# A change to a kernel

A Trainium2 kernel in raw Bass. Each change is traced through the code before it is run; then its result is given, and at the end why.

## The inputs

From the reference program:

~~~python
D_MODEL = 2048
BATCH = 1
SEQ = 256
DEPTH = 1
CHUNK = 64
D_HGRN = D_MODEL // 2
HGRN_HEAD_DIM = 128
HGRN_HEADS = D_HGRN // HGRN_HEAD_DIM
D_POOL = D_MODEL - D_HGRN
POOL_WINDOWS = (2, 4, 8, 16)
N_POOL_GROUPS = len(POOL_WINDOWS)
POOL_GROUP_DIM = D_POOL // N_POOL_GROUPS
D_IN = 4 * D_HGRN + D_POOL
D_FF = 5632
RMS_EPS = 1e-6
kernel_name = "hymba_style_hgrn2_pool_macaron_block"
_drawn_inputs = setup_inputs
def setup_inputs(seed: int = 0) -> dict:
    key = jax.random.key(seed)
    ks = jax.random.split(key, 20)
    n = jax.random.normal
    def gain(k, d):
        return 1.0 + 0.02 * n(k, (DEPTH, d), jnp.float32)
    return {
        "x": n(ks[0], (BATCH, SEQ, D_MODEL), jnp.float32),
        "ffn1_pre_g": gain(ks[1], D_MODEL),
        "ffn1_w_gate": n(ks[2], (DEPTH, D_MODEL, D_FF), jnp.float32) * D_MODEL ** -0.5,
        "ffn1_w_up": n(ks[3], (DEPTH, D_MODEL, D_FF), jnp.float32) * D_MODEL ** -0.5,
        "ffn1_w_down": n(ks[4], (DEPTH, D_FF, D_MODEL), jnp.float32) * D_FF ** -0.5,
        "ffn1_post_g": gain(ks[5], D_MODEL),
        "mix_pre_g": gain(ks[6], D_MODEL),
        "w_in": n(ks[7], (DEPTH, D_MODEL, D_IN), jnp.float32) * D_MODEL ** -0.5,
        "hgrn_lb_logits": n(ks[8], (DEPTH + 1, D_HGRN), jnp.float32),
        "hgrn_g_norm": gain(ks[9], HGRN_HEAD_DIM),
        "w_pool": n(ks[10], (DEPTH, N_POOL_GROUPS, POOL_GROUP_DIM, POOL_GROUP_DIM), jnp.float32) * POOL_GROUP_DIM ** -0.5,
        "pool_scale": gain(ks[11], D_POOL),
        "w_out": n(ks[12], (DEPTH, D_MODEL, D_MODEL), jnp.float32) * D_MODEL ** -0.5,
        "mix_post_g": gain(ks[13], D_MODEL),
        "ffn2_pre_g": gain(ks[14], D_MODEL),
        "ffn2_w_gate": n(ks[15], (DEPTH, D_MODEL, D_FF), jnp.float32) * D_MODEL ** -0.5,
        "ffn2_w_up": n(ks[16], (DEPTH, D_MODEL, D_FF), jnp.float32) * D_MODEL ** -0.5,
        "ffn2_w_down": n(ks[17], (DEPTH, D_FF, D_MODEL), jnp.float32) * D_FF ** -0.5,
        "ffn2_post_g": gain(ks[18], D_MODEL),
    }
def setup_inputs(seed=0):
    import zlib
    import numpy as np
    out = dict(_drawn_inputs(seed))
    spreads = {}
    factors = {'ffn1_pre_g': 3.28,
     'ffn1_post_g': 4.731,
     'hgrn_g_norm': 24.148,
     'pool_scale': 18.369,
     'mix_post_g': 10.977,
     'ffn2_pre_g': 18.521,
     'ffn2_post_g': 35.168}
    for name, (base, spread) in spreads.items():
        noise = np.random.default_rng([zlib.crc32(name.encode()), seed]).standard_normal(out[name].shape)
        drawn = base * np.exp(spread * noise) if base else spread * noise
        out[name] = __import__('jax').numpy.asarray(drawn.astype(out[name].dtype))
    for name, factor in factors.items():
        out[name] = (out[name] * factor).astype(out[name].dtype)
    return out
~~~

## The kernel

This version passes the check below. Parts that the changes do not touch are left out, as marked.

~~~python
import concourse.bass as bass
from concourse import mybir
from concourse.alu_op_type import AluOpType as ALU
from contextlib import ExitStack
P = 128
SEQ, D, FF = 256, 2048, 5632
TOK = SEQ // P
KC = D // P
FC = FF // P
NT = 512
FTILES = FF // NT
DN = D // NT
DH = D // 2
HEADS = DH // P
INTILES = 5 * DH // NT
WINDOWS = (2, 4, 8, 16)
WMAX = max(WINDOWS)
EPS = 1e-6
LEVELS = (1, 2, 4, 8, 16, 32, 64)
RING = 8
AHEAD = 5
SPLIT = 4
UNITS = {1: ((0, 0), (0, 1), (1, 0), (1, 1), (0, 2), (1, 2), (0, 3), (1, 3)),
         2: ((0, 0), (1, 0), (0, 1), (1, 1), (0, 2), (1, 2), (0, 3), (1, 3))}
XCOLS = ((0, 256), (256, 512), (512, 1024), (1024, 1536), (1536, 2048))
PAIRS = (0, 1, 2, 3)
PLAIN = 4
DP, DK0 = 5, 8
DORDER = list(range(DK0)) + list(range(DK0 + 2 * DP, FC))
DL = len(DORDER)
DGROUP = ((10, 15, 20, 25, 30), (8, 13, 18, 23, 28))
RORDER = (6, 7, 2, 3, 0, 1, 4, 5)
HORDER = (0, 1, 4, 2, 5, 6, 3, 7, 8, 9, 10)
HPLACE = {5: 4, 8: 5, 11: 6, 14: 3, 16: 7, 19: 8, 23: 9, 27: 10}
NS = len(PAIRS)
UP = 16 + 2 * PLAIN * (FTILES - 1)
NQ = NS * (FTILES - 1)
U1 = 0
D1 = U1 + UP
IN = D1 + 2 * DL
OUT = IN + 8 * INTILES
U2 = OUT + 2 * KC
D2 = U2 + UP
END = D2 + 2 * DL
def slot(g):
    for b, d in ((U1, D1), (U2, D2)):
        if b + 16 <= g < d:
            return (g - b) % 4
        if b <= g < b + 16:
            return ((g - b + 4) % RING if b == U1 else
                    RORDER[g - b] if g < b + 8 else (6, 7, 4, 5, 0, 1, 2, 3)[g - b - 8])
        if d <= g < d + 2 * DL:
            i, p = divmod(g - d, DL)
            if not i and p < 4:
                return (0, 1, 4, 5)[p]
            if i and (p < 2 or p >= DL - 2):
                return 4 + p % 2
            return (p - 2) % 4
    return RORDER[(g - IN) % RING]
LOADS, FREED = [], []
for _g in range(END):
    _same = [i for i in range(_g) if slot(i) == slot(_g)]
    LOADS.append(len(_same) + 1)
    FREED.append(_same[-1] + 1 if _same else 0)
def area(q):
    return (q + 1) % 2
GQ = FTILES - 2
VQ = NQ - GQ
def vector_sums(f, j, s):
    return VQ * f + (s + 1 if j == 1 else NS + (NS - 1) * (j - 2) + s)
T2, T4, T3, T1, B22, B11, B21 = range(7)
G_FFN1, G_MIX, G_FFN2, LB0, LB1, PSC = 0, 16, 32, 48, 56, 64
VROWS = 72
# ... lines 74 to 79 stand in the diff
    f32r = mybir.dt.float32r
    i32 = mybir.dt.int32
    ACT = mybir.ActivationFunctionType
    AX = mybir.AxisListType
    K = 1024
    base = (nc.sbuf_base + 63) // 64 * 64
    def at(name, kib, shape, dt=f32):
        return nc.alloc_sbuf_tensor_at(name, shape, dt, offset=base + int(kib * K))
    raw = at("raw", 0, [P, RING, 1024])
    wlo = at("wlo", 0, [P, RING, 1024], f32r)
    whi = at("whi", 32, [P, RING, 1024], f32r)
    hT = at("hT", 64, [P, FC, SEQ])
    hT_lo = at("hT_lo", 64, [P, FC, SEQ], f32r)
    hT_hi = at("hT_hi", 108, [P, FC, SEQ], f32r)
    sraw = [at("srawA", 16, [P, 7, NT]), at("srawB", 108, [P, 7, NT])]
    slo = [at("sloA", 16, [P, 7, NT], f32r), at("sloB", 108, [P, 7, NT], f32r)]
    shi = [at("shiA", 48, [P, 7, NT], f32r), at("shiB", 122, [P, 7, NT], f32r)]
    xf = at("xf", 88, [P, NS, 2, SEQ])
    Sf = at("Sf", 96, [P, 4, NS, P])
    S_hi = at("S_hi", 136, [P, 3, NS, P], f32r)
    S_lo = at("S_lo", 142, [P, 3, NS, P], f32r)
    U = [at(f"U{n}", kib, [P, NT]) for n, kib in enumerate((148, 150, 30, 62))]
    xT_hi = at("xT_hi", 152, [P, KC, SEQ], f32r)
    xT_lo = at("xT_lo", 168, [P, KC, SEQ], f32r)
    dS_hi = at("dS_hi", 156, [P, 3, DP, P], f32r)
    dSf = at("dSf", 163.5, [P, 3, DP, P])
    dS_lo = at("dS_lo", 163.5, [P, 3, DP, P], f32r)
    DU = [[at(f"DU{i}{n}", kib, [P, NT]) for n, kib in enumerate(kibs)]
          for i, kibs in enumerate(((152, 154, 172, 174), (172, 174, 176, 178)))]
    x = at("x", 184, [P, TOK, D])
    nat = at("nat", 200, [P, TOK, NT])
    ident = at("ident", 204, [P, P])
    vrow = at("vrow", 204.5, [P, P])
    flip = at("flip", 204.5, [P, P])
    vcol = at("vcol", 205, [P, VROWS])
    ss = at("ss", 205.5, [P, 6, TOK, DN])
    ms = at("ms", 205.75, [P, 6, TOK])
    rr = at("rr", 205.875, [P, 6, TOK])
    mhalf = at("mhalf", 206, [P, TOK * HEADS])
    lbt = at("lbt", 206.125, [P, 6, HEADS])
    hss = at("hss", 206.375, [P, TOK, HEADS])
    hms = at("hms", 206.5, [P, TOK, HEADS])
# ... lines 122 to 129 stand in the diff
    vrest = at("vrest", 64, [P, P])
    T = at("T", 64, [P, TOK, HEADS, P])
    pooledT = at("pooledT", 64, [P, HEADS, SEQ])
    u_sb = at("u_sb", 72, [P, TOK, DH])
    qP = at("qP", 80, [P, TOK, HEADS, P])
    osq = at("osq", 80, [P, TOK, DH])
    kP = at("kP", 116, [P, HEADS, P])
    kR = at("kR", 88, [P, TOK, HEADS, P])
    orn = at("orn", 88, [P, TOK, DH])
    v_sb = at("v_sb", 96, [P, TOK, DH])
    mask = at("mask", 104, [P, len(LEVELS), P])
    wp_sb = at("wp_sb", 108, [P, 8, 256])
    S = at("S", 124, [P, HEADS, 3 * P])
    sg = at("sg", 136, [P, TOK, DH])
    band = at("band", 144, [P, len(WINDOWS), SEQ + P])
    gn_sb = at("gn_sb", 150.5, [P, P])
    with ExitStack() as ctx:
        ps = [ctx.enter_context(nc.psum_tensor(f"ps{i}", [P, NT], f32)) for i in range(8)]
        def sem(name):
            return ctx.enter_context(nc.semaphore(name))
        raw_in = [sem(f"raw_in{i}") for i in range(RING)]
        s_in = [sem("s_in_a"), sem("s_in_b")]
        s_t, s_tp, s_hi, s_lo = sem("s_t"), sem("s_tp"), sem("s_hi"), sem("s_lo")
        sf_ok, sfhi_ok, sprep_ok = sem("sf_ok"), sem("sfhi_ok"), sem("sprep_ok")
        p_done, p1_ok, post_ok = sem("p_done"), sem("p1_ok"), sem("post_ok")
        d_in, d_t, d_hi, d_lo = sem("d_in"), sem("d_t"), sem("d_hi"), sem("d_lo")
        dsf_ok, dshi_ok, dslo_ok = sem("dsf_ok"), sem("dshi_ok"), sem("dslo_ok")
        d_done, d_p1, d_post = sem("d_done"), sem("d_p1"), sem("d_post")
        h_ev = sem("h_ev")
        hi_ready, lo_ready = sem("hi_ready"), sem("lo_ready")
        w_used = sem("w_used")
        x_in = [sem(f"x_in{i}") for i in range(len(XCOLS))]
        vec_in, vrest_in, gain_in, mixw_in = sem("vec_in"), sem("vrest_in"), sem("gain_in"), sem("mixw_in")
        ident_ok, flip_ok, consts_ok = sem("ident_ok"), sem("flip_ok"), sem("consts_ok")
        turned_ok, k_ok, kp_ok = sem("turned_ok"), sem("k_ok"), sem("kp_ok")
        vcol_tr, vcol_ok = sem("vcol_tr"), sem("vcol_ok")
        silu_ok, h_ok = sem("silu_ok"), sem("h_ok")
        h_tr, h_hi, h_lo = sem("h_tr"), sem("h_hi"), sem("h_lo")
        y_done, y_free, y_sq = sem("y_done"), sem("y_free"), sem("y_sq")
        ms_ok, r_ok = sem("ms_ok"), sem("r_ok")
        xn_ok, x_sq = sem("xn_ok"), sem("x_sq")
        x_tr, x_hi, x_lo = sem("x_tr"), sem("x_hi"), sem("x_lo")
        u_tr, u_hi, u_lo = sem("u_tr"), sem("u_hi"), sem("u_lo")
        dv, gp = sem("dv"), sem("gp")
        nat_ok, in_tr, in_ev, fk_ok = sem("nat_ok"), sem("in_tr"), sem("in_ev"), sem("fk_ok")
        lb_in, lb_exp = sem("lb_in"), sem("lb_exp")
        lev_ready, lev_done, s_last = sem("lev_ready"), sem("lev_done"), sem("s_last")
        o_done, o_sq, hms_ok, hr_ok, orn_ok = (sem(n) for n in ("o_done", "o_sq", "hms_ok", "hr_ok", "orn_ok"))
        pool_mm, pool_ev, wp_mm, yp_hi, yp_lo = (sem(n) for n in ("pool_mm", "pool_ev", "wp_mm", "yp_hi", "yp_lo"))
        yrec_ok, yr_tr, yr_hi, yr_lo = (sem(n) for n in ("yrec_ok", "yr_tr", "yr_hi", "yr_lo"))
        out_ok = sem("out_ok")
        block = ctx.enter_context(nc.Block())
        in_cols = [DH + NT * t for t in range(2)] + [NT * t for t in range(2)] + \
                  [2 * DH + NT * t for t in range(2)] + [4 * DH + NT * t for t in range(2)] + \
                  [3 * DH + NT * t for t in range(2)]
        out_kc = list(range(KC // 2, KC)) + list(range(KC // 2))
        def flat(ap):
            return ap.rearrange("p a b -> p (a b)")
        @block.sync
        def _(sp):
            def load(g, src):
                if FREED[g]:
                    sp.wait_ge(w_used, FREED[g])
                dst = raw[:, slot(g), :]
                if src.shape[1] == 2:
                    dst = dst.rearrange("p (c f) -> p c f", c=2)
                sp.dma_start(dst, src).then_inc(raw_in[slot(g)], 16)
            def up(b, w):
                f = 0 if b == U1 else 1
                rows = [m[0].rearrange("(c p) f -> p c f", p=P) for m in w]
                def part(m, pair, j):
                    return rows[m][:, 2 * pair:2 * pair + 2, j * NT:(j + 1) * NT]
# ... lines 202 to 215 left out
                            sp.dma_start(sraw[a][:, T1:T1 + 2, :], part(1, PAIRS[s], j)).then_inc(s_in[a], 16)
                for h in range(16):
                    if not f and h in (1, 2, 6, 8):
                        load_x({1: 1, 2: 2, 6: 3, 8: 4}[h])
                    load(b + h, part(h % 2, h // 2, 0))
                    if h == 11:
                        sums(1, 0)
                sums(1, 1)
                for h in range(4):
                    half(1, h)
                for j in range(1, FTILES):
                    half(j, 4)
                    sums(j, 2)
                    half(j, 5)
                    half(j, 6)
                    sums(j, 3)
                    half(j, 7)
                    if j < FTILES - 1:
                        half(j + 1, 0)
                        sums(j + 1, 0)
                        half(j + 1, 1)
                        sums(j + 1, 1)
                        half(j + 1, 2)
                        half(j + 1, 3)
            def out_projection():
                rows = wout_d[0].rearrange("(c p) n -> p c n", p=P)
                for i in range(2):
                    for n in range(KC):
                        load(OUT + KC * i + n, rows[:, out_kc[n], 1024 * i:1024 * (i + 1)])
            def down(f, b, w):
                rows = w[0].rearrange("(c p) n -> p c n", p=P)
                def sums(i, s):
                    if s == 0:
                        sp.wait_ge(w_used, b + DL * i + (2 if i else 4))
                    k = DK0 + 2 * s
                    for t, n, products in ((B11, 2 * i, 2), (T1, 2 * i + 1, 4)):
                        if s:
                            sp.wait_ge(d_done, 7 * (DP * (2 * f + i) + s - 1) + products)
                        sp.dma_start(sraw[0][:, t:t + 2, :], rows[:, k:k + 2, n * NT:(n + 1) * NT]).then_inc(d_in, 16)
                for i in range(2):
                    for n in range(DL):
                        if i == 0 and n == 2:
                            sp.wait_ge(p_done, 7 * NQ * (f + 1))
                        if i == 1 and n == 0:
                            sp.wait_ge(d_done, 7 * DP * (2 * f + 1))
                        if i == 1 and n == DL - 2:
                            sp.wait_ge(d_done, 7 * DP * (2 * f + 2))
                        if n == (6 if i else 8):
                            sums(i, 0)
                        if n - 4 in DGROUP[i][:-1]:
                            sums(i, DGROUP[i].index(n - 4) + 1)
                        load(b + DL * i + n, rows[:, DORDER[n], 1024 * i:1024 * (i + 1)])
            xv = x_d[0].rearrange("(t p) d -> p t d", p=P)
            def load_x(n):
                cols = slice(*XCOLS[n])
                sp.dma_start(x[:, :, cols], xv[:, :, cols]).then_inc(x_in[n], 16)
            sp.dma_start(vrow[0:VEARLY, :], g1pre_d.rearrange("a (c p) -> (a c) p", p=P)).then_inc(vec_in, 16)
            load_x(0)
            up(U1, (w1g_d, w1u_d))
            down(0, D1, w1d_d)
            rows = win_d[0].rearrange("(c p) f -> p c f", p=P)
            for t in range(INTILES):
                for q in range(8):
                    load(IN + 8 * t + q, rows[:, 2 * q:2 * q + 2, in_cols[t]:in_cols[t] + NT])
            out_projection()
# ... lines 281 to 287 stand in the diff
            sp.wait_ge(out_ok, 16 * len(stores))
        @block.gpsimd
        def _(pool):
            count = [0]
            def link(ins):
                count[0] += 1
                ins.then_inc(gp, 1)
                pool.wait_ge(gp, count[0])
            link(nc.gpsimd.memset(ident[:], 0.0))
            nc.gpsimd.affine_select(out=ident[:], in_=ident[:], compare_op=ALU.not_equal, fill=1.0, base=0,
                                    pattern=[[-1, P]], channel_multiplier=1).then_inc(ident_ok, 1)
            link(nc.gpsimd.memset(mhalf[:], -0.5))
            def inv_root(n, k, t0=0, t1=TOK):
                pool.wait_ge(ms_ok, n)
                nc.gpsimd.tensor_tensor(rr[:, k, t0:t1], ms[:, k, t0:t1], mhalf[:, t0:t1], ALU.pow).then_inc(r_ok, 1)
            def load_gain(b, gain):
                pool.wait_ge(w_used, b)
                pool.dma_start(gpost[:], gain[0:1, :].broadcast_to([P, D])).then_inc(gain_in, 16)
            def token_sums(f):
                if f:
                    pool.wait_ge(u_lo, 24)
                else:
                    pool.wait_ge(x_lo, NS)
                link(nc.gpsimd.tensor_tensor(xf[:].rearrange("p n c t -> p (n c) t"), xT_hi[:, 0:2 * NS, :].bitcast(f32),
                                             xT_lo[:, 0:2 * NS, :].bitcast(f32), ALU.add))
                a11, a12, a21, a22 = (xf[:, :, c, t * P:(t + 1) * P] for t in range(TOK) for c in range(2))
                link(nc.gpsimd.tensor_tensor(Sf[:, 0], a21, a22, ALU.add))
                link(nc.gpsimd.tensor_tensor(Sf[:, 1], Sf[:, 0], a11, ALU.subtract))
                link(nc.gpsimd.tensor_tensor(Sf[:, 2], a21, a11, ALU.subtract))
                nc.gpsimd.tensor_tensor(Sf[:, 3], a12, Sf[:, 1], ALU.subtract).then_inc(sf_ok, 1)
            def group_sums(f):
                for j in range(1, FTILES - 1):
                    q = NS * j
                    w = sraw[area(q)]
                    pool.wait_ge(s_in[area(q)], 32 * (NQ // 2 * f + q // 2 + 1))
                    pool.wait_ge(p1_ok, (FTILES - 1) * f + j)
                    link(nc.gpsimd.tensor_tensor(w[:, T3, :], w[:, T1, :], w[:, B22, :], ALU.subtract))
                    link(nc.gpsimd.tensor_tensor(w[:, T1, :], w[:, T1, :], w[:, B11, :], ALU.subtract))
                    link(nc.gpsimd.tensor_tensor(w[:, T2, :], w[:, B22, :], w[:, T1, :], ALU.subtract))
                    nc.gpsimd.tensor_tensor(w[:, T4, :], w[:, B21, :], w[:, T2, :], ALU.subtract).then_inc(s_tp, 1)
            token_sums(0)
            inv_root(1, 0)
            group_sums(0)
            load_gain(D1, g1post_d)
            pool.wait_ge(vcol_tr, 1)
            link(nc.gpsimd.memset(flip[:], 0.0))
            nc.gpsimd.affine_select(out=flip[:], in_=flip[:], compare_op=ALU.not_equal, fill=1.0, base=1 - P,
                                    pattern=[[1, P]], channel_multiplier=1).then_inc(flip_ok, 1)
            inv_root(2, 1, 0, 1)
            inv_root(3, 1, 1, 2)
            pool.wait_ge(w_used, IN)
            pool.dma_start(gn_sb[:], gnorm_d[0:1, :].broadcast_to([P, P])).then_inc(mixw_in, 16)
            pool.dma_start(wp_sb[:], wpool_d[0].rearrange("g (c p) d -> p (g c) d", p=P)).then_inc(mixw_in, 16)
            inv_root(4, 2)
            for wi, w in enumerate(WINDOWS):
                link(nc.gpsimd.memset(band[:, wi, :], 1.0 / w))
                for t in range(w - 1):
                    link(nc.gpsimd.memset(band[:, wi, t:t + 1], 1.0 / (t + 1)))
                for c0, n, first, step, one in ((0, SEQ, 0, 1, ident), (SEQ, P, P - 1, -1, flip)):
                    b = band[:, wi, c0:c0 + n]
                    link(nc.gpsimd.affine_select(out=b, in_=b, compare_op=ALU.is_ge, fill=0.0, base=-first,
                                                 pattern=[[1, n]], channel_multiplier=-step))
                    link(nc.gpsimd.affine_select(out=b, in_=b, compare_op=ALU.is_ge, fill=0.0, base=first + w - 1,
                                                 pattern=[[-1, n]], channel_multiplier=step))
                    link(nc.gpsimd.tensor_tensor(b[:, 0:P], b[:, 0:P], one[:], ALU.subtract))
            for li, m in enumerate(LEVELS):
# ... lines 354 to 365 left out
            nc.gpsimd.tensor_tensor(flat(hrr[:]), flat(hms[:]), mhalf[:], ALU.pow).then_inc(hr_ok, 1)
# ... lines 367 to 376 left out
        def _(act):
# ... lines 378 to 384 left out
            def block_hi(f, j, s):
# ... lines 386 to 388 left out
                nc.scalar.activation(flat(shi[a][:, B22:B21 + 1, :]), flat(sraw[a][:, B22:B21 + 1, :]),
                                     ACT.Copy).then_inc(s_hi, 1)
            def sum_hi(f, j, s):
# ... lines 392 to 397 left out
                nc.scalar.activation(flat(shi[a][:, T2:T1 + 1, :]), flat(sraw[a][:, T2:T1 + 1, :]),
# ... lines 399 to 401 left out
            def square(dst, src, signal):
# ... lines 403 to 405 left out
                before.append((signal, squares[signal]))
# ... lines 407 to 414 left out
            def x_square(n):
                for t in range(TOK):
                    square(ss[:, 0, t, n:n + 1], x[:, t, n * NT:(n + 1) * NT], x_sq)
            def unit_square(k, step, u):
                t, n = UNITS[step][u]
                act.wait_ge(xn_ok, 8 * (step - 1) + u + 1)
                square(ss[:, k, t, n:n + 1], x[:, t, n * NT:(n + 1) * NT], x_sq)
            def unit_hi(step, g0, u):
                t, n = UNITS[step][u]
                act.wait_ge(u_tr, 8 * (step - 1) + u + 1)
                act.wait_ge(xn_ok, 8 * (step - 1) + {0: 3 - step, 4: 6, 6: 8}.get(u, u + 1))
# ... lines 426 to 430 left out
            def hidden_out(f, j):
                for c in range(2):
                    act.wait_ge(h_tr, 2 * (FTILES * f + j) + 1 + c)
                    nc.scalar.activation(flat(hT[:, 4 * j + 2 * c:4 * j + 2 * c + 2, :]), ps[4 + c][:],
                                         ACT.Copy).then_inc(h_ev, 1)
            def hidden_hi(f, u):
# ... lines 437 to 441 left out
                nc.scalar.activation(flat(hT_hi[:, 4 * u:4 * u + 4, :]), flat(hT[:, 4 * u:4 * u + 4, :]),
                                     ACT.Copy).then_inc(h_hi, 1)
            def down_block_hi(f, i, s):
                act.wait_ge(d_in, 32 * (DP * (2 * f + i) + s + 1))
                nc.scalar.activation(flat(shi[0][:, B22:B21 + 1, :]), flat(sraw[0][:, B22:B21 + 1, :]),
                                     ACT.Copy).then_inc(d_hi, 1)
            def down_sum_hi(f, i, s):
                act.wait_ge(d_t, DP * (2 * f + i) + s + 1)
                nc.scalar.activation(flat(shi[0][:, T2:T1 + 1, :]), flat(sraw[0][:, T2:T1 + 1, :]),
# ... lines 451 to 454 left out
            def silu(b, j):
# ... lines 456 to 461 left out
                for t in range(TOK):
                    nc.scalar.activation(nat[:, t, :], ps[t][:], ACT.Silu,
                                         scale=rr[:, k, t:t + 1]).then_inc(silu_ok, 1)
# ... lines 465 to 640 left out
            for p in range(SPLIT, 8 * INTILES):
# ... lines 642 to 645 left out
                if 1 <= t <= 4 and h == 4:
# ... lines 647 to 649 left out
                    for c in range(2):
                        nc.scalar.activation(flat(dst[:, c, h0:h0 + 4, :]), ps[4 + c][:], fn).then_inc(in_ev, 1)
                if p >= 40 and (p - 40) % 3 == 0 and (p - 40) // 3 < len(LEVELS):
# ... lines 653 to 658 left out
                    for b in range(TOK):
                        src, dst = (flat(t3).rearrange("p (g two m) -> p g two m", two=2, m=m) for t3 in (kR[:, b], kP[:]))
# ... lines 661 to 667 left out
                if p == 68:
                    act.wait_ge(o_done, 1)
                    for c in range(4):
                        nc.scalar.activation(osq[:, c // 2, NT * (c % 2):NT * (c % 2 + 1)], ps[4 + c][:],
                                             ACT.Square).then_inc(o_sq, 1)
                if p == 73:
                    act.wait_ge(pool_mm, 1)
                    for c in range(2):
                        nc.scalar.activation(flat(pooledT[:, 2 * c:2 * c + 2, :]), ps[4 + c][:],
# ... lines 677 to 685 left out
                if h == 7:
# ... lines 687 to 692 left out
                    c0 = 0 if t < 4 else NT * (t % 2)
                    for b in range(TOK):
                        nc.scalar.activation(dst[:, b, c0:c0 + NT], ps[2 * (t % 2) + b][:],
                                             ACT.Silu if t >= 8 else ACT.Copy,
                                             scale=rr[:, 2, b:b + 1]).then_inc(nat_ok, 1)
            for i in range(2):
                for h in range(KC):
                    if i == 0 and h in (0, 4):
                        act.wait_ge(yr_tr, h // 4 + 1)
                        for c in range(2):
                            nc.scalar.activation(flat(yT_hi[:, h + 2 * c:h + 2 * c + 2, :]), ps[4 + h // 2 + c][:],
# ... lines 704 to 713 left out
        def _(dve):
# ... lines 715 to 728 left out
            def block_sums(f, j, s):
# ... lines 730 to 734 left out
                else:
# ... lines 736 to 738 left out
                    link(V.tensor_tensor(w[:, T3:T1 + 1, :], w[:, T1:T1 + 1, :].broadcast_to([P, 2, NT]),
# ... lines 740 to 744 left out
                V.tensor_tensor(flat(slo[a][:, B22:B21 + 1, :]), flat(w[:, B22:B21 + 1, :]),
                                flat(shi[a][:, B22:B21 + 1, :]).bitcast(f32), ALU.subtract).then_inc(s_lo, 1)
            def sum_lo(f, j, s):
# ... lines 748 to 750 left out
                V.tensor_tensor(flat(slo[a][:, T2:T1 + 1, :]), flat(sraw[a][:, T2:T1 + 1, :]),
                                flat(shi[a][:, T2:T1 + 1, :]).bitcast(f32), ALU.subtract).then_inc(s_lo, 1)
# ... lines 753 to 761 left out
            def x_lo_part(step, g0, s):
                dve.wait_ge(x_hi, 8 * step + s + 1)
                for c in range(2):
                    k = 2 * s + c
                    ins = V.scalar_tensor_tensor(out=xT_lo[:, k, :], in0=ps[TB[s % 3]][:, c * SEQ:(c + 1) * SEQ],
                                                 scalar=vcol[:, g0 + k:g0 + k + 1], in1=xT_hi[:, k, :].bitcast(f32),
                                                 op0=ALU.mult, op1=ALU.subtract)
                ins.then_inc(x_lo, 1)
            def unit_lo(step, g0, u):
                t, n = UNITS[step][u]
                dve.wait_ge(u_hi, 8 * (step - 1) + u + 1)
                for c in range(4):
                    k = 4 * n + c
                    ins = V.scalar_tensor_tensor(out=xT_lo[:, k, t * P:(t + 1) * P], in0=ps[TB[u % 3]][:, c * P:(c + 1) * P],
                                                 scalar=vcol[:, g0 + k:g0 + k + 1],
                                                 in1=xT_hi[:, k, t * P:(t + 1) * P].bitcast(f32),
                                                 op0=ALU.mult, op1=ALU.subtract)
                    if c % 2:
                        ins.then_inc(u_lo, 1)
            def mean_square(k, signal, n, t0=0, t1=TOK, over=1.0):
                dve.wait_ge(signal, n)
                link(V.tensor_reduce(out=ms[:, k, t0:t1], in_=ss[:, k, t0:t1, :], op=ALU.add, axis=AX.X))
                V.tensor_scalar(ms[:, k, t0:t1], ms[:, k, t0:t1], over / D, over * EPS,
                                ALU.mult, ALU.add).then_inc(ms_ok, 1)
            def hidden_lo(f, u):
                dve.wait_ge(h_hi, FTILES * f + HORDER.index(u) + 1)
                V.tensor_tensor(flat(hT_lo[:, 4 * u:4 * u + 4, :]), flat(hT[:, 4 * u:4 * u + 4, :]),
                                flat(hT_hi[:, 4 * u:4 * u + 4, :]).bitcast(f32), ALU.subtract).then_inc(h_lo, 1)
            def down_token_sums(f):
# ... lines 791 to 793 left out
                link(V.tensor_tensor(dSf[:, 0], a21, a22, ALU.add))
# ... lines 795 to 802 left out
            def down_block_sums(f, i, s):
# ... lines 804 to 808 left out
                link(V.tensor_tensor(w[:, T3:T1 + 1, :], w[:, T1:T1 + 1, :].broadcast_to([P, 2, NT]),
# ... lines 810 to 812 left out
            def down_block_lo(f, i, s):
# ... lines 814 to 817 left out
                V.tensor_tensor(flat(slo[0][:, B22:B21 + 1, :]), flat(w[:, B22:B21 + 1, :]),
                                flat(shi[0][:, B22:B21 + 1, :]).bitcast(f32), ALU.subtract).then_inc(d_lo, 1)
            def down_sum_lo(f, i, s):
                dve.wait_ge(d_hi, 2 * (DP * (2 * f + i) + s) + 2)
                V.tensor_tensor(flat(slo[0][:, T2:T1 + 1, :]), flat(sraw[0][:, T2:T1 + 1, :]),
                                flat(shi[0][:, T2:T1 + 1, :]).bitcast(f32), ALU.subtract).then_inc(d_lo, 1)
            def down_combine(f, i):
                D_U = DU[i]
                def add(out, a, b, products, after=None):
# ... lines 827 to 829 left out
                    V.tensor_tensor(out[:], a[:], b[:], ALU.add).then_inc(d_post, 1)
                dve.wait_ge(d_p1, 2 * f + i + 1)
                add(D_U[1], ps[6], D_U[0], 2)
                add(ps[0], ps[0], D_U[0], 3)
                add(D_U[2], ps[7], D_U[1], 4, after=1)
                add(D_U[3], ps[5], D_U[1], 5, after=1)
                add(ps[1], ps[1], D_U[2], 6, after=3)
                add(D_U[0], ps[5], D_U[2], 6, after=3)
                add(ps[2], ps[2], D_U[3], 7, after=4)
                add(ps[3], ps[3], D_U[0], 7, after=6)
            def gated(b, j):
                f, k = (0, 0) if b == U1 else (1, 4)
                dve.wait_ge(w_used, b + 16 + 2 * PLAIN * j)
                for t in range(TOK):
                    dve.wait_ge(silu_ok, 2 * (FTILES * f + j) + t + 1)
                    V.scalar_tensor_tensor(out=nat[:, t, :], in0=ps[2 + t][:], scalar=rr[:, k, t:t + 1],
                                           in1=nat[:, t, :], op0=ALU.mult, op1=ALU.mult).then_inc(h_ok, 1)
            def combine(f, j):
                pp = (FTILES - 1) * f + j - 1
                def add(out, a, b, products, after=None):
# ... lines 850 to 852 left out
                    V.tensor_tensor(out[:], a[:], b[:], ALU.add).then_inc(post_ok, 1)
                dve.wait_ge(p1_ok, pp + 1)
                add(U[1], ps[6], U[0], 2)
                add(ps[0], ps[0], U[0], 3)
                add(U[2], ps[7], U[1], 4, after=1)
                add(U[3], ps[5], U[1], 5, after=1)
                add(ps[1], ps[1], U[2], 6, after=3)
                add(U[0], ps[5], U[2], 6, after=3)
                add(ps[2], ps[2], U[3], 7, after=4)
                add(ps[3], ps[3], U[0], 7, after=6)
# ... lines 863 to 922 left out
            def y_gain(d, i, t, n):
                c = 2 * i + n
                V.tensor_tensor(yg[d][t, c][:], ps[2 * n + t][:], gpost[:, c * NT:(c + 1) * NT],
                                ALU.mult).then_inc(y_free, 1)
# ... lines 927 to 937 left out
            def residual(d, k, t, n):
                xt = x[:, t, n * NT:(n + 1) * NT]
                V.scalar_tensor_tensor(out=xt, in0=yg[d][t, n][:], scalar=rr[:, k, t:t + 1], in1=xt,
                                       op0=ALU.mult, op1=ALU.add).then_inc(xn_ok, 1)
            def to_mixer(k, b, g0):
                def unit(u):
                    residual(0, k, *UNITS[1][u])
# ... lines 945 to 953 left out
                lo(b + 2)
                unit_lo(1, g0, 0)
                token_root(0, k, 1)
                last_gain(0, 1, 1)
                lo(b + 3)
                unit_lo(1, g0, 1)
                dve.wait_ge(y_free, 8)
                dve.wait_ge(r_ok, 3)
                unit(2)
                unit(3)
                unit_lo(1, g0, 2)
                unit(4)
                unit_lo(1, g0, 3)
                unit(5)
                lo(b + 4)
                unit_lo(1, g0, 4)
                unit(6)
                unit_lo(1, g0, 5)
                unit(7)
                lo(b + 5)
                unit_lo(1, g0, 6)
                lo(b + 6)
                unit_lo(1, g0, 7)
                lo(b + 7)
                lo(b + 8)
            def to_ffn2(k, b, g0):
                def unit(u):
                    residual(1, k, *UNITS[2][u])
                lo(b + 1)
                last_gain(1, 0, 0)
                token_root(1, k, 0)
                last_gain(1, 0, 1)
                dve.wait_ge(y_free, 12)
                dve.wait_ge(r_ok, 5)
                unit(0)
                last_gain(1, 1, 0)
                lo(b + 2)
                unit_lo(2, g0, 0)
                token_root(1, k, 1)
                last_gain(1, 1, 1)
                lo(b + 3)
                dve.wait_ge(r_ok, 6)
                unit(1)
                unit(2)
                unit(3)
                unit_lo(2, g0, 1)
                lo(b + 4)
                unit_lo(2, g0, 2)
                lo(b + 5)
                dve.wait_ge(y_free, 16)
                unit(4)
                unit_lo(2, g0, 3)
                lo(b + 6)
                unit(5)
                unit_lo(2, g0, 4)
                lo(b + 7)
                unit(6)
                unit(7)
                unit_lo(2, g0, 5)
                lo(b + 8)
            def tail(d, k):
                last_gain(d, 0, 0)
                for t in range(TOK):
                    token_root(d, k, t)
# ... lines 1018 to 1027 stand in the diff
                for i in range(2):
                    for n in range(5, DL + 2) if i == 0 else range(3, DL + 1):
                        if i == 0 and n == 6:
                            down_token_sums_lo(f)
                            hidden_lo(f, 2)
                        if n == DGROUP[i][0] - 2:
                            down_block_sums(f, i, 0)
                        if n + 1 in DGROUP[i]:
                            if n + 1 > DGROUP[i][0]:
                                down_block_sums(f, i, DGROUP[i].index(n + 1))
                            down_block_lo(f, i, DGROUP[i].index(n + 1))
                        if n == DGROUP[i][-1] + 2:
                            down_combine(f, i)
                        lo(b + DL * i + n)
                        if n + 1 in DGROUP[i]:
                            down_sum_lo(f, i, DGROUP[i].index(n + 1))
                        if i == 0 and n in HPLACE:
                            hidden_lo(f, HPLACE[n])
                    if i == 0:
                        dve.wait_ge(gain_in, 16 * (d + 1))
                        pair_middle(d, b + DL, b + DL + 2)
            dve.wait_ge(vcol_tr, 1)
            V.tensor_copy(vcol[:, 0:VEARLY], ps[0][:, 0:VEARLY]).then_inc(vcol_ok, 1)
            dve.wait_ge(vcol_ok, 1)
            x_lo_part(0, G_FFN1, 0)
            up(U1)
            down(D1, 0)
            to_mixer(1, IN, G_MIX)
            def level_pairs(tensor, b, m):
                return flat(tensor[:, b]).rearrange("p (g two m) -> p g two m", two=2, m=m)
            def take_level(li):
                m = LEVELS[li]
                for c in range(2):
                    found = ps[6 + c][:].rearrange("p (h b g m) -> p h b g m", h=4, b=TOK, m=m)
                    for b in range(TOK):
                        dst = S[:, 4 * c:4 * c + 4, b * P:(b + 1) * P].rearrange("p h (g two m) -> p h g two m", two=2, m=m)
                        msk = mask[:, li, 64 * b:64 * b + 64].rearrange("p (g m) -> p g m", m=m).bitcast(i32)
                        ins = V.copy_predicated(dst[:, :, :, 1 - b, :], msk.unsqueeze(1).broadcast_to([P, 4, 64 // m, m]),
                                                found[:, :, b])
                ins.then_inc(lev_ready, 1)
            def next_level(li):
                m = LEVELS[li]
                pairs = [[level_pairs(t4, b, m) for t4 in (qP, kR, T)] for b in range(TOK)]
                order = [(0, 1, m - 1), (1, 0, 0)]
                def whole(b, side):
                    end = order[b][2]
                    return pairs[b][2][:, :, side, end:end + 1].broadcast_to([P, 512 // m, m])
                for b in range(TOK):
                    early, late, end = order[b]
                    k = pairs[b][1]
                    V.tensor_tensor(k[:, :, early, :], k[:, :, early, :], whole(b, late), ALU.mult).then_inc(k_ok, 1)
                for b in range(TOK):
                    early, late, end = order[b]
                    q = pairs[b][0]
                    ins = V.tensor_tensor(q[:, :, late, :], q[:, :, late, :], whole(b, early), ALU.mult)
                link(ins)
                if li < len(LEVELS) - 1:
                    for b in range(TOK):
                        early, late, end = order[b]
                        f = pairs[b][2]
                        ins = V.tensor_tensor(f[:, :, late, end:end + 1], f[:, :, late, end:end + 1],
                                              f[:, :, early, end:end + 1], ALU.mult)
                    link(ins)
            for p in range(SPLIT, 8 * INTILES):
                t, h = p // 8, p % 8
# ... lines 1093 to 1097 left out
                if p == 8:
                    dve.wait_ge(turned_ok, 1)
                    V.tensor_reduce(out=ms[:, 2, 0:1], in_=ss[:, 2, 0:1, :], op=ALU.add, axis=AX.X)
                    link(V.tensor_reduce(out=ms[:, 2, 1:2], in_=ps[6][:, 0:DN], op=ALU.add, axis=AX.X))
                    V.tensor_scalar(ms[:, 2, :], ms[:, 2, :], 1.0 / D, EPS, ALU.mult, ALU.add).then_inc(ms_ok, 1)
                if p == 11:
                    dve.wait_ge(lb_exp, 1)
                    link(V.tensor_tensor(tmp, l0, l1, ALU.add))
                    link(V.reciprocal(rec, tmp))
                    link(V.tensor_tensor(lb, l0, rec, ALU.mult))
                    link(V.tensor_scalar(omlb, lb, -1.0, 1.0, ALU.mult, ALU.add))
                if t in (1, 2) and h == 5:
                    dve.wait_ge(in_ev, 2 * t)
                    h0 = 4 * (t - 1)
                    for hh in range(h0, h0 + 4):
                        ins = V.tensor_scalar(T[:, :, hh, :], T[:, :, hh, :], omlb[:, hh:hh + 1], lb[:, hh:hh + 1],
                                              ALU.mult, ALU.add)
                    link(ins)
                    V.tensor_scalar(kR[:, :, h0:h0 + 4, :].rearrange("p b h t -> p b (h t)"),
                                    T[:, :, h0:h0 + 4, :].rearrange("p b h t -> p b (h t)"), -1.0, 1.0,
                                    ALU.mult, ALU.add).then_inc(fk_ok, 1)
                if p == 40:
                    dve.wait_ge(lev_done, 1)
                    for c in range(4):
                        for q in range(2):
                            V.tensor_tensor(S[:, 2 * c + q, 0:SEQ].rearrange("p (b t) -> p b t", b=2),
                                            ps[4 + c][:, SEQ * q:SEQ * (q + 1)].rearrange("p (b t) -> p b t", b=2),
                                            ident[:].unsqueeze(1).broadcast_to([P, 2, P]), ALU.mult)
                    q_all, f_all = (t4[:].rearrange("p b h t -> p (b h t)") for t4 in (qP, T))
                    link(V.tensor_tensor(q_all, q_all, f_all, ALU.mult))
# ... lines 1128 to 1134 left out
                if p == 69:
                    dve.wait_ge(o_sq, 4)
                    link(V.tensor_reduce(out=hss[:], in_=osq[:].rearrange("p t (h v) -> p t h v", v=P),
                                         op=ALU.add, axis=AX.X))
                    V.tensor_scalar(hms[:], hss[:], 1.0 / P, EPS, ALU.mult, ALU.add).then_inc(hms_ok, 1)
                if p == 70:
                    dve.wait_ge(hr_ok, 1)
                    for c in range(4):
                        b, h0 = c // 2, 4 * (c % 2)
                        V.tensor_tensor(orn[:, b, P * h0:P * (h0 + 4)].rearrange("p (h v) -> p h v", v=P),
                                        ps[4 + c][:].rearrange("p (h v) -> p h v", v=P),
                                        hrr[:, b, h0:h0 + 4].unsqueeze(2).broadcast_to([P, 4, P]),
                                        ALU.mult).then_inc(orn_ok, 1)
                if p == 71:
# ... lines 1149 to 1151 left out
                    link(V.tensor_tensor(o3, o3, gn_sb[:].unsqueeze(1).broadcast_to([P, 2 * HEADS, P]), ALU.mult))
                if p == 73:
                    dve.wait_ge(pool_mm, 1)
                    for c in range(2, 4):
                        V.tensor_copy(flat(pooledT[:, 2 * c:2 * c + 2, :]), ps[4 + c][:]).then_inc(pool_ev, 1)
                if p == 75:
                    dve.wait_ge(nat_ok, 18)
                    for b in range(TOK):
                        V.tensor_tensor(orn[:, b, 0:NT], orn[:, b, 0:NT], sg[:, b, 0:NT], ALU.mult).then_inc(yrec_ok, 1)
                if p == 77:
                    for c in range(4):
                        dve.wait_ge(yp_hi, c + 1)
                        for q in range(2):
                            n = 2 * c + q
                            ins = V.scalar_tensor_tensor(out=yT_lo[:, 8 + n, :], in0=ps[4 + c][:, SEQ * q:SEQ * (q + 1)],
                                                         scalar=vcol[:, PSC + n:PSC + n + 1],
                                                         in1=yT_hi[:, 8 + n, :].bitcast(f32),
                                                         op0=ALU.mult, op1=ALU.subtract)
# ... lines 1170 to 1172 left out
            for b in range(TOK):
                V.tensor_tensor(orn[:, b, NT:DH], orn[:, b, NT:DH], sg[:, b, NT:DH], ALU.mult).then_inc(yrec_ok, 1)
            for i in range(2):
                for h in range(KC):
                    if i == 0 and h in (0, 4):
                        for c in range(2):
                            dve.wait_ge(yr_hi, h // 2 + c + 1)
                            V.tensor_tensor(flat(yT_lo[:, h + 2 * c:h + 2 * c + 2, :]), ps[4 + h // 2 + c][:],
                                            flat(yT_hi[:, h + 2 * c:h + 2 * c + 2, :]).bitcast(f32),
# ... lines 1182 to 1192 left out
        def _(pe):
            mm = nc.tensor.matmul
            def three(bank, a_hi, a_lo, s, c0, start, stop, skip=False):
                mm(bank, a_hi, whi[:, s, c0:c0 + NT], start=start, stop=False, skip_group_check=skip)
                mm(bank, a_hi, wlo[:, s, c0:c0 + NT], start=False, stop=False, skip_group_check=skip)
                return mm(bank, a_lo, whi[:, s, c0:c0 + NT], start=False, stop=stop, skip_group_check=skip)
            def narrow_half(g, n, banks):
                pe.wait_ge(lo_ready, g + 1)
                for c in range(2):
                    k = 2 * n + c
                    for t in range(TOK):
                        ins = three(banks[t][:], xT_hi[:, k, t * P:(t + 1) * P], xT_lo[:, k, t * P:(t + 1) * P],
                                    slot(g), c * NT, k == 0, k == KC - 1)
                ins.then_inc(w_used, 1)
            def wide(g, n, t, k, a_hi, a_lo, start=False, stop=False, skip=False):
                return three(ps[2 * n + t][:], a_hi[:, k, t * P:(t + 1) * P], a_lo[:, k, t * P:(t + 1) * P],
                             slot(g), n * NT, start, stop, skip)
# ... lines 1210 to 1253 left out
            def transpose_unit(step, u):
# ... lines 1255 to 1257 left out
                pe.wait_ge(xn_ok, 8 * (step - 1) + u + 1)
# ... lines 1259 to 1265 left out
            def first_halves():
                transpose_unit(1, 1)
                for t in range(TOK):
                    pe.wait_ge(y_free, 5 + 2 * t)
                    for h in range(SPLIT):
# ... lines 1271 to 1275 left out
                        for c in range(2):
                            k = 2 * h + c
                            ins = three(ps[t][:], xT_hi[:, k, t * P:(t + 1) * P], xT_lo[:, k, t * P:(t + 1) * P],
                                        slot(IN + h), c * NT, k == 0, False)
# ... lines 1280 to 1287 left out
            def both_first_halves(b):
                for t in range(TOK):
                    for h in range(SPLIT):
# ... lines 1291 to 1299 left out
                        for c in range(2):
                            k = 2 * i + c
                            ins = three(ps[2 * m + t][:], xT_hi[:, k, t * P:(t + 1) * P], xT_lo[:, k, t * P:(t + 1) * P],
                                        slot(b + h), c * NT, k == 0, False)
# ... lines 1304 to 1393 left out
            def half(b, j, h):
# ... lines 1395 to 1399 left out
                for t in range(TOK):
# ... lines 1401 to 1404 left out
                    for c in range(2):
                        k = 2 * (NS + i) + c
                        ins = three(ps[2 * m + t][:], xT_hi[:, k, t * P:(t + 1) * P], xT_lo[:, k, t * P:(t + 1) * P],
                                    slot(g), c * NT, i == 0 and c == 0 and not (m == 1 and t == 0),
# ... lines 1409 to 1499 left out
            for p in range(SPLIT, 8 * INTILES):
# ... lines 1501 to 1503 left out
                if p == 8:
                    pe.wait_ge(y_free, 8)
                    pe.wait_ge(x_sq, TOK * DN * 2)
                    mm(ps[6][:, 0:DN], flip[:], ss[:, 2, 1, :], start=True, stop=True).then_inc(turned_ok, 1)
# ... lines 1508 to 1575 left out
            def before_first(h):
                if h == 3:
                    pe.wait_ge(yrec_ok, 4)
                    transpose_tile(orn, NT, (6, 7), yr_tr, False, flip)
# ... lines 1580 to 1594 left out
def kernel(**inputs):
# ... lines 1596 to 1601 left out
    for name in _INS:
        a = _np.ascontiguousarray(inputs[name])
        arrays[f"in_{name}_dram"] = a
        args.append(nc.dram_tensor(f"in_{name}_dram", a.shape, _mybir.dt.from_np(a.dtype), kind="ExternalInput").ap())
    for i, (shape, dtype) in enumerate(_OUTS):
        dt = _mybir.dt.from_np(_np.dtype(dtype))
        args.append(nc.dram_tensor(f"out_{i}_dram", shape, dt, kind="ExternalOutput").ap())
# ... lines 1609 to 1611 left out
~~~

## The check

Each version is built for the chip and then run in the instruction-level simulator with its race detector on. The run must end, and the outputs must be finite and agree with the reference within bounds. A version can fail by a data race, a semaphore race, a deadlock, NaN or inf, wrong values, a read of memory that it has not written, or a refusal by the build. The simulator fills memory that was never written with NaN and refuses most reads of bytes that still belong to an earlier tile. The race detector takes semaphore waits and drains, with what follows from them, as order. Queue order serves between TensorE's matmuls and transposes, except in the row-tile case below; on another engine it does not order a compute instruction's write after an earlier compute instruction's read, whatever the distance. It also counts as data races, when nothing orders them, two engines on one PSUM bank and 32-partition quadrant, reads included; two matmuls from different row tiles of one tiling mode into one bank and quadrant; and two Pool instructions in which different Q7 cores both read or both write the same 16 partitions, the cores being counted from each operand's start partition. A wait on an engine's compute instruction covers its earlier compute instructions. Most reads of SBUF or PSUM bytes last written under another tensor's name are refused, padding included.

## Change 1, to the kernel above

~~~diff
--- before.py
+++ after.py
@@ -74,6 +74,8 @@
 VEARLY = G_MIX
 TB = (4, 5, 6)
 JUNK = 7
+YPLACE = ((152, 154, 200, 202, 160, 162, 164, 166), (156, 158, 200, 202, 160, 162, 164, 166),
+          (152, 160, 154, 162, 200, 164, 202, 166))
 def build(nc, x_d, g1pre_d, w1g_d, w1u_d, w1d_d, g1post_d, mixpre_d, win_d, lb_d, gnorm_d,
           wpool_d, psc_d, wout_d, mixpost_d, g2pre_d, w2g_d, w2u_d, w2d_d, g2post_d, out_d):
     f32 = mybir.dt.float32
@@ -122,8 +124,11 @@
     hrr = at("hrr", 206.625, [P, TOK, HEADS])
     yg = [{tn: at(f"yg{d}{tn[0]}{tn[1]}", kib, [P, NT]) for tn, kib in
            zip(UNITS[1] if d == 0 else UNITS[2],
-               (152, 154, 200, 202, 160, 162, 164, 166) if d != 1 else (156, 158, 200, 202, 160, 162, 164, 166))}
+               YPLACE[d])}
           for d in range(3)]
+    yg_last = at("yg_last", 160, [P, 3 * NT])
+    for n in range(3):
+        yg[2][1, n] = yg_last[:, n * NT:(n + 1) * NT]
     gpost = at("gpost", 176, [P, D])
     yT_hi = hT_hi
     yT_lo = hT_lo
@@ -281,7 +286,7 @@
             up(U2, (w2g_d, w2u_d))
             down(1, D2, w2d_d)
             ov = out_d[0].rearrange("(t p) d -> p t d", p=P)
-            stores = [(0, 0, 2), (0, 2, 2)] + [(1, n, 1) for n in range(DN)]
+            stores = [(0, 0, 2), (0, 2, 2), (1, 0, 3), (1, 3, 1)]
             for t, n, w in stores:
                 sp.wait_ge(xn_ok, TOK * DN * 2 + DN * t + n + w)
                 sp.dma_start(ov[:, t, n * NT:(n + w) * NT], x[:, t, n * NT:(n + w) * NT]).then_inc(out_ok, 16)
@@ -1018,10 +1023,15 @@
                     last_gain(d, t, 1)
                     dve.wait_ge(y_free, 8 * d + 6 + 2 * t)
                     dve.wait_ge(r_ok, 3 * d + 2 + t)
-                    for n in range(DN):
-                        residual(d, k, t, n)
                     if t == 0:
+                        for n in range(DN):
+                            residual(d, k, t, n)
                         last_gain(d, 1, 0)
+                    else:
+                        xt = x[:, t, 0:3 * NT]
+                        V.scalar_tensor_tensor(out=xt, in0=yg_last[:], scalar=rr[:, k, t:t + 1], in1=xt,
+                                               op0=ALU.mult, op1=ALU.add).then_inc(xn_ok, 3)
+                        residual(d, k, t, 3)
             def down(b, d):
                 f = 0 if b == D1 else 1
                 down_token_sums(f)
~~~

### Trace

1. The diff by hunks.
 - Hunk 1 adds `YPLACE`, three tuples of KiB offsets.
 - Hunk 2 places `yg[d]` by `YPLACE[d]`, adds `yg_last` at 160 KiB with shape [P, 1536], and rebinds `yg[2][1, n]` for n = 0, 1, 2 to slices of it.
 - Hunk 3 (sync queue) turns the `stores` list into (0,0,2), (0,2,2), (1,0,3), (1,3,1), with waits on `xn_ok` and increments of `out_ok`.
 - Hunk 4 (`tail`, vector engine) keeps four residuals for t = 0 and replaces three of the four for t = 1 with one 1536-wide instruction that increments `xn_ok` by 3.

2. Placement of d = 0 and d = 1. The old expression gave (152, 154, 200, 202, 160, ...) for d != 1 and (156, 158, 200, 202, ...) for d = 1. `YPLACE[0]` and `YPLACE[1]` repeat these, so the first two uses keep their bytes.

3. Placement of d = 2. The zip runs over `UNITS[2]` = (0,0), (1,0), (0,1), (1,1), (0,2), (1,2), (0,3), (1,3).
 - Before: (0,0) 152, (1,0) 154, (0,1) 200, (1,1) 202, (0,2) 160, (1,2) 162, (0,3) 164, (1,3) 166.
 - After: (0,0) 152, (1,0) 160, (0,1) 154, (1,1) 162, (0,2) 200, (1,2) 164, (0,3) 202, (1,3) 166.
 - `yg_last` covers 3 × 512 × 4 = 6144 bytes, 160 to 166 KiB, so its slices sit at 160, 162 and 164, matching the table.
 The set of bytes is the same as before, but which unit uses which bytes has moved.

4. Store counts. The base is `TOK * DN * 2` = 2 × 4 × 2 = 16. The waits are 16+0+0+2 = 18, 16+0+2+2 = 20, 16+4+0+3 = 23 and 16+4+3+1 = 24. `xn_ok` goes 17 to 20 by the four t = 0 residuals, then 23 by the joined instruction, then 24. The final wait is 16 × 4 = 64 with four DMAs of 16 each. Every value is reachable and covers its data.

5. The joined instruction. `out` and `in1` are both `x[:, 1, 0:1536]`, `in0` is `yg_last[:]`, and all are fp32 in SBUF starting at partition 0. The scalar is `rr[:, k, 1:2]`, a [P, 1] operand as before. Output equals input element for element, so there is no shifted overlap. Is an increment of 3 on a compute instruction legal? The Trainium skill (Kernel Development and Optimization) lists compute semaphores as incrementing by 1, which leaves some doubt about a build refusal; the printed code does not settle it.

6. Names of `yg_last`. `y_gain` writes `yg[d][t, c][:]`, which for d = 2, t = 1, c = 0..2 is now a slice of `yg_last`, and the joined read names `yg_last` too. Writer and reader share the name. `yg[2][1, 3]` stays a tensor of its own at 166 and is read by `residual(d, k, t, 3)`. This closes as regards names.

7. When are the units written? `y_gain(d, i, t, n)` has `c = 2 * i + n` and reads `ps[2 * n + t]`. For i = 0 it writes columns c = 0 and 1 for both t, that is (0,0), (0,1), (1,0), (1,1). In `down`, the vector engine calls `pair_middle(d, b + DL, b + DL + 2)` after the i = 0 loop and before the i = 1 loop. Its body is left out, but banks 0..3 are accumulated afresh for i = 1, and `tail` waits `y_free` >= 8*d + 6 + 2*t: with d = 2 that is 22 at t = 0, meaning 16 from before, 4 from the middle and 2 from `last_gain`. So four gains, including (1,0) and (1,1), are done in the middle of `down(D2, 2)`.

8. What lives at 160 to 164 KiB at that moment?
 - `dS_hi` at 156 has shape [P, 3, 5, 128], 15 blocks of 512 bytes = 7.5 KiB, 156 to 163.5.
 - `dSf` and `dS_lo` at 163.5 cover 163.5 to 171.
 - `DU[0]` sits at 152, 154, 172, 174 and belongs to i = 0; `DU[1]` sits at 172 to 180.
 The old middle units at 152, 154, 200 and 202 avoided 156 to 171 altogether. The new (1,0) write covers 160 to 162 and the new (1,1) write 162 to 164. Together they hit `dS_hi` blocks 8 to 14 (sum 1 for s = 3 and 4, and all of sum 2), and the first 512 bytes of `dS_lo` (sum 0, s = 0).

9. Is `dS` still needed after the middle? `down_token_sums(f)` is called once before the loop over i, and `down_token_sums_lo(f)` only under `if i == 0 and n == 6`. Nothing printed in the i = 1 loop rebuilds the sums. Yet i = 1 runs its own products: `DGROUP[1]` = (8, 13, 18, 23, 28), `down_block_sums(f, i, ...)`, `down_sum_lo` and `down_combine` run for i = 1, and the sync engine waits `d_done` >= 7 * DP * (2*f + 2), which counts 35 products for each i. The rows k = 8 to 17 are the same for both i, since only the columns change, so the hidden-side sums in `dS_hi` and `dS_lo` are shared by both halves. The PE product body is left out, but these are token-side sums built for it.

10. Order of the damage. The last i = 0 reads of `dS` precede the middle gains, because the gains read banks that `down_combine` finished for i = 0, after all its products. For i = 1 the PE must see the middle banks freed before accumulating into `ps[0..3]` again, and its grouped products come later, near n = 8. The PE reads of `dS_hi` and `dS_lo` therefore probably follow the vector writes in a semaphore order rather than racing them. The explicit PE waits are in left-out lines.

11. What the read meets. In group s = 0 of i = 1 a product taking sum 2 reads block 10 of `dS_hi`, at 161 to 161.5 KiB, last written as `yg_last`; `dS_lo` block 0 at 163.5 is overwritten too. This read of bytes last written under another tensor's name is refused. If it were allowed, the gained outputs would serve as stationary sums and give wrong numbers.

12. The remaining last-half units: (0,2) at 200 and (0,3) at 202 lie in `nat`, idle once the gated stage is past. (1,2) at 164 and (1,3) at 166 are written in `tail`, where `dS` is spent. These close.

13. Weighing. Counts, stores and the wide residual hold. The moved middle units land on live token sums on every schedule. The expected first sign is a refused read of `dS_hi` or `dS_lo` bytes in the second half of the last down projection; a race report is second, an increment refusal third.

Verdict before the run: it reads memory that it has not written, or goes out of bounds (chance of passing: 4 in 100).

### Result

The version read memory that it had not written, or went out of bounds.

~~~text
RuntimeError: Attempt to read data for sbuf tensor dS_lo_73 (id: 30) accessed memory that's potentially conflicting with
  - yg_last_120 (line 89, 
~~~

## Trying a fix

Steps 8 and 11 found this: the refused `dS_lo_73` read meets `yg_last_120` where the middle unit (1,1) covers 162 to 164 KiB. The cut message names no bytes. Both middle units of `yg_last` need bytes outside 156 to 171; 152 to 156 supplies them.

~~~diff
--- before.py
+++ after.py
@@ -76,5 +76,5 @@
 JUNK = 7
 YPLACE = ((152, 154, 200, 202, 160, 162, 164, 166), (156, 158, 200, 202, 160, 162, 164, 166),
-          (152, 160, 154, 162, 200, 164, 202, 166))
+          (200, 152, 202, 154, 160, 156, 164, 166))
 def build(nc, x_d, g1pre_d, w1g_d, w1u_d, w1d_d, g1post_d, mixpre_d, win_d, lb_d, gnorm_d,
           wpool_d, psc_d, wout_d, mixpost_d, g2pre_d, w2g_d, w2u_d, w2d_d, g2post_d, out_d):
@@ -127,5 +127,5 @@
                YPLACE[d])}
           for d in range(3)]
-    yg_last = at("yg_last", 160, [P, 3 * NT])
+    yg_last = at("yg_last", 152, [P, 3 * NT])
     for n in range(3):
         yg[2][1, n] = yg_last[:, n * NT:(n + 1) * NT]
~~~

The middle units now use 152, 154, 200 and 202, the original middle bytes. Only (1,2), written in `tail`, takes 156 to 158, after the products that read `dS_hi`. `yg_last` stays contiguous from 152 to 158, clear of `DU[1]` at 172 to 180. The main risk is a hidden wait tied to unit order, since (0,0) moves to 200 and (1,0) to 152. The increment of 3 already passed the build; its count stays reachable. Chance of passing: 88 in 100.

The patched version passed the check.

The run confirms that the new offsets remove the refused read with no order added, though the patched version was not run on a chip. The patch cures the fault and keeps the joined residual, its increment of 3 and the fewer stores. That the write at 156 follows the products that read `dS_hi` rests on left-out lines; the pass fits it.

## Why change 1 failed

The check's rule decides the case: most reads of bytes last written under another tensor's name are refused, this read of `dS_lo` included. Before the change the placement protected the sums from the middle gains: the `yg[2]` units written between the halves kept clear of them, and the `yg[2]` units on their bytes were written only in `tail`. `down_token_sums` runs once per `down`, so both halves share what it builds.

On a chip the overwritten sums would likely feed wrong products; not run.

The trace in hindsight. The real cause was reached. Steps 7 and 8 decided it: 16 + 4 + 2 = 22 puts four gains before the second half, and (160 − 156) / 0.5 = 8 is the first `dS_hi` block hit. The message settles step 11 on the `dS_lo` side, which that step named second. It also answers step 5: the build took the increment of 3, since the simulator ran. Steps 9 and 10 rested partly on left-out product and wait lines; the message confirms that `dS_lo` was still read, but not the order of the PE waits. The patched version passed with the counts of step 4 unchanged.

To carry over. When scratch tiles are moved within the same set of bytes so that neighbours become contiguous, check for each tile when it is first written and what else on those bytes is still to be read then. Here two `yg[2]` tiles written between the halves of a loop took over bytes that, among the `yg[2]` tiles, only those written after it had used.
